# A change to a kernel

A Trainium2 kernel in raw Bass. Each change is traced through the code before it is run; then its result is given, and at the end why.

## The inputs

From the reference program:

~~~python
D_MODEL = 1024
BATCH = 1
SEQ = 512
DEPTH = 2
DEC_BATCH = 1
DEC_SEQ = 32
PAST_LEN = 256
CHUNK = 64
A_PAST_CHUNKS = 8
N_HEADS_A = 8
HEAD_DIM_A = 64
REL_MIN = -(CHUNK - 1)
REL_MAX = 2 * CHUNK
N_REL = REL_MAX - REL_MIN + 1
N_HEADS_B = 4
HEAD_K_B = 64
HEAD_V_B = 128
GATE_RANK = 16
GATE_NORM = 16.0
CONV_W = 31
D_FF = 4 * D_MODEL
N_AB_LAYERS = (DEPTH + 1) // 2
N_C_LAYERS = DEPTH // 2
EPS = 1e-6
WA = N_HEADS_A * HEAD_DIM_A
KB = N_HEADS_B * HEAD_K_B
VB = N_HEADS_B * HEAD_V_B
P_AB = 3 * WA + 2 * KB + 2 * VB + GATE_RANK
kernel_name = "chunk_band_gla_conformer_hybrid_step"
_drawn_inputs = setup_inputs
def setup_inputs(seed: int = 0) -> dict:
    key = jax.random.key(seed)
    ks = jax.random.split(key, 32)
    def nrm(k, shape, scale):
        return jax.random.normal(k, shape, jnp.float32) * scale
    la_len = min(A_PAST_CHUNKS * CHUNK, PAST_LEN)
    return {
        "x_prompt": nrm(ks[0], (BATCH, SEQ, D_MODEL), 1.0),
        "x_sample": nrm(ks[1], (DEC_BATCH, DEC_SEQ, D_MODEL), 1.0),
        "cache_a_k": nrm(ks[2], (N_AB_LAYERS, DEC_BATCH, la_len, N_HEADS_A, HEAD_DIM_A), 1.0),
        "cache_a_v": nrm(ks[3], (N_AB_LAYERS, DEC_BATCH, la_len, N_HEADS_A, HEAD_DIM_A), 1.0),
        "state_b": nrm(ks[4], (N_AB_LAYERS, DEC_BATCH, N_HEADS_B, HEAD_K_B, HEAD_V_B), 0.5),
        "cache_c": nrm(ks[5], (N_C_LAYERS, DEC_BATCH, CONV_W - 1, D_MODEL), 0.5),
        "norm_mix_g": 1.0 + nrm(ks[6], (DEPTH, D_MODEL), 0.02),
        "norm_ffn_g": 1.0 + nrm(ks[7], (DEPTH, D_MODEL), 0.02),
        "w_in_ab": nrm(ks[8], (N_AB_LAYERS, D_MODEL, P_AB), D_MODEL ** -0.5),
        "a_q_norm_g": 1.0 + nrm(ks[9], (N_AB_LAYERS, HEAD_DIM_A), 0.02),
        "a_k_norm_g": 1.0 + nrm(ks[10], (N_AB_LAYERS, HEAD_DIM_A), 0.02),
        "a_rel_bias": nrm(ks[11], (N_AB_LAYERS, N_HEADS_A, N_REL), 0.5),
        "b_gate_w_up": nrm(ks[12], (N_AB_LAYERS, GATE_RANK, KB), GATE_RANK ** -0.5),
        "b_gate_b": nrm(ks[13], (N_AB_LAYERS, KB), 0.1),
        "b_out_norm_g": 1.0 + nrm(ks[14], (N_AB_LAYERS, HEAD_V_B), 0.02),
        "w_out_ab": nrm(ks[15], (N_AB_LAYERS, D_MODEL, D_MODEL), D_MODEL ** -0.5),
        "c_w_pw1": nrm(ks[16], (N_C_LAYERS, D_MODEL, 2 * D_MODEL), D_MODEL ** -0.5),
        "c_b_pw1": nrm(ks[17], (N_C_LAYERS, 2 * D_MODEL), 0.02),
        "c_w_dw": nrm(ks[18], (N_C_LAYERS, CONV_W, D_MODEL), CONV_W ** -0.5),
        "c_b_dw": nrm(ks[19], (N_C_LAYERS, D_MODEL), 0.02),
        "c_ln_g": 1.0 + nrm(ks[20], (N_C_LAYERS, D_MODEL), 0.02),
        "c_ln_b": nrm(ks[21], (N_C_LAYERS, D_MODEL), 0.02),
        "c_w_pw2": nrm(ks[22], (N_C_LAYERS, D_MODEL, D_MODEL), D_MODEL ** -0.5),
        "c_b_pw2": nrm(ks[23], (N_C_LAYERS, D_MODEL), 0.02),
        "w_ffn_up": nrm(ks[24], (DEPTH, D_MODEL, D_FF), D_MODEL ** -0.5),
        "w_ffn_down": nrm(ks[25], (DEPTH, D_FF, D_MODEL), D_FF ** -0.5),
    }
def setup_inputs(seed=0):
    import zlib
    import numpy as np
    out = dict(_drawn_inputs(seed))
    spreads = {}
    factors = {'a_q_norm_g': 111.813,
     'b_out_norm_g': 16.531,
     'c_b_dw': 3.75,
     'c_ln_g': 141.157,
     'c_ln_b': 126.556,
     'c_b_pw2': 96.759,
     'norm_ffn_g': 5.043,
     'a_rel_bias': 4.889}
    for name, (base, spread) in spreads.items():
        noise = np.random.default_rng([zlib.crc32(name.encode()), seed]).standard_normal(out[name].shape)
        drawn = base * np.exp(spread * noise) if base else spread * noise
        out[name] = __import__('jax').numpy.asarray(drawn.astype(out[name].dtype))
    for name, factor in factors.items():
        out[name] = (out[name] * factor).astype(out[name].dtype)
    return out
~~~

## The kernel

This version passes the check below. Parts that the changes do not touch are left out, as marked.

~~~python
from contextlib import ExitStack
import concourse.bass as bass
from concourse import mybir
F32 = mybir.dt.float32
F32R = mybir.dt.float32r
ACT = mybir.ActivationFunctionType
ALU = mybir.AluOpType
AX = mybir.AxisListType
P = 128
D = 1024
KT = D // P
SEQ, DEC = 512, 32
TOK = SEQ + DEC
# ... lines 14 to 17 left out
HA, DA = 8, 64
HB, DKB, DVB = 4, 64, 128
PAST = 256
NREL = 192
RANK = 16
CONV = 31
PAD = CONV - 1
CW = SEQ + PAD + DEC + 2
PE_TAPS = 14
PAIRS = PE_TAPS // 2
LAST_PAIR = (PE_TAPS, PE_TAPS + 1)
CROSS = LAST_PAIR[1] + 1 - PAIRS
# ... lines 30 to 38 left out
X_MIX0, X_CAT, X_FFN0, X_MIX1, X_FFN1 = (8 * n for n in range(5))
V_MIX, V_FFN, V_B1, V_BDW, V_LNG, V_LNB, V_B2, V_GB, V_ON, V_QG, V_KG = 0, 16, 32, 48, 56, 64, 72, 80, 82, 83, 84
V_N = 85
# ... lines 42 to 48 left out
def hybrid_kernel(nc, x_prompt, x_sample, cache_a_k, cache_a_v, state_b, cache_c, norm_mix_g, norm_ffn_g,
# ... lines 50 to 56 left out
    def sem(name):
        return ctx.enter_context(nc.semaphore(name))
    resid = sb(ctx, "resid", [P, KT, TOK])
# ... lines 60 to 68 left out
    ident = sb(ctx, "ident", [P, P])
    ones = sb(ctx, "ones", [P, P])
# ... lines 71 to 73 left out
    vec_rows = sb(ctx, "vec_rows", [V_N, P])
    vecs = sb(ctx, "vecs", [P, V_N])
    g_qk = sb(ctx, "g_qk", [P, 8])
    eps = sb(ctx, "eps", [P, 1])
    w_dw = sb(ctx, "w_dw", [P, KT, CONV])
    dw_swap = sb(ctx, "dw_swap", [P, KT, CROSS])
    cc_T = sb(ctx, "cc_T", [P, KT, PAD])
# ... lines 81 to 88 left out
    no_use = sb(ctx, "no_use", [P, 1])
    with ExitStack() as over:
        x_h = sb(over, "x_h", [P, KT, TOK], F32R)
        x_l = sb(over, "x_l", [P, KT, TOK], F32R)
# ... lines 93 to 102 left out
    with ExitStack() as over:
        sb(over, "under_x", [P, 2, KT, TOK])
        with ExitStack() as mix:
            x_rows = sb(mix, "x_rows", [P, TT + 1, D])
            dw_rows = sb(mix, "dw_rows", [CONV, D])
            dw_cross = sb(mix, "dw_cross", [CROSS, D])
            cc_rows = sb(mix, "cc_rows", [PAD, D])
        with ExitStack() as mix:
            proj = sb(mix, "proj", [P, N_PROJ, TOK])
            lr = sb(mix, "lr", [RANK, TOK])
            with ExitStack() as part:
                qk_sq = sb(part, "qk_sq", [P, 8, TOK])
                wlr = sb(part, "wlr", [P, KT, RANK])
                wlr_h = sb(part, "wlr_h", [P, KT, P], F32R)
                wlr_l = sb(part, "wlr_l", [P, KT, P], F32R)
            with ExitStack() as part:
                bias = sb(part, "bias", [P, 4, 512])
                cv_rows = sb(part, "cv_rows", [P, 2, HA * DA])
# ... lines 121 to 135 left out
    ccn = [a[0:PAD].rearrange("p k t -> p (k t)")[:, 0:D] for a in (relu, relu2)]
# ... lines 137 to 142 left out
    last_rows = proj[0:HA, N_PROJ - 2:N_PROJ, :].rearrange("p a t -> p (a t)")
    rel, rel_u = last_rows[:, 0:NREL], last_rows[:, NREL:NREL + 640].rearrange("p (o n) -> p o n", o=1)
# ... lines 145 to 147 left out
    spare = resid[:].rearrange("p k t -> p (k t)")
    v_rows = spare[:, 0:(TT + 1) * HA * DA].rearrange("p (c n) -> p c n", n=HA * DA)
    ck_T = spare[:, 2560:2560 + 4 * PAST].rearrange("p (a t) -> p a t", t=PAST)
    resid_dram = nc.dram_tensor("resid_scratch", (P, KT * TOK), F32, kind="Internal").ap()
    ps = ctx.enter_context(nc.psum_tensor("ps", [P, 8, 512], F32))
    rel_dram = nc.dram_tensor("rel_scratch", (HA, 640), F32, kind="Internal").ap()
    def slot(m):
        return ps[:, 2 * m:2 * m + 2, 0:HALF]
    def flat(m):
        return ps[:, 2 * m:2 * m + 2, :].rearrange("p a b -> p (a b)")
# ... lines 158 to 162 left out
        return slice(c * P, c * P + (P if c < TT else DEC))
    def frames_back(c):
        return slice(TOK - frames(c).stop, TOK - frames(c).start)
    def width(c):
        return P if c < TT else DEC
    x_landed = [sem(f"x_landed{c}") for c in range(TT + 1)]
    gains_landed, rows_landed = sem("gains_landed"), sem("rows_landed")
# ... lines 170 to 176 stand in the diff
    vec_ready = sem("vec_ready")
    gemm_done = sem("gemm_done")
    slot_free = [sem("slot_free0"), sem("slot_free1")]
    sq_ready, sumsq_step, ms_ready, std_ready, rstd_ready = (sem(n) for n in (
        "sq_ready", "sumsq_step", "ms_ready", "std_ready", "rstd_ready"))
    xn_ready, xh_ready, xl_ready = sem("xn_ready"), sem("xh_ready"), sem("xl_ready")
    relu2_done, hidh_done, hidl_done = sem("relu2_done"), sem("hidh_done"), sem("hidl_done")
    wlr_hi, wlr_lo = sem("wlr_hi"), sem("wlr_lo")
    qk_sq_ready, qk_ms, qk_std, qk_norm = (sem(n) for n in ("qk_sq_ready", "qk_ms", "qk_std", "qk_norm"))
    resid_saved, resid_back = sem("resid_saved"), sem("resid_back")
    lev_ready = [sem("lev_ready0"), sem("lev_ready1")]
    rel_built, rel_stored, bias_landed, bias_ready = (sem(n) for n in (
        "rel_built", "rel_stored", "bias_landed", "bias_ready"))
    lr_done, lr_ready, gate_done, gate_abs, gate_min, gate_ln, bt_ready, eb_ready = (sem(n) for n in (
        "lr_done", "lr_ready", "gate_done", "gate_abs", "gate_min", "gate_ln", "bt_ready", "eb_ready"))
    rows_T = sem("rows_T")
    rows_out = [sem("rows_out_a"), sem("rows_out_v")]
    inverse_ready = sem("inverse_ready")
    silu_done, rows_made = sem("silu_done"), sem("rows_made")
    pair_zero, masks_ready, corners_ready = (sem(n) for n in ("pair_zero", "masks_ready", "corners_ready"))
    score_done, score_read, nmax_ready, exp_done, prob_ready, probT_done, probT_ready, o_done, o_copied = (
        sem(n) for n in ("score_done", "score_read", "nmax_ready", "exp_done", "prob_ready", "probT_done",
                         "probT_ready", "o_done", "o_copied"))
    lev_diff, lev_exp, kd_diff, kd_exp, kd_ready, kd_T, kd_rows_ready = (sem(n) for n in (
        "lev_diff", "lev_exp", "kd_diff", "kd_exp", "kd_ready", "kd_T", "kd_rows_ready"))
    pairs_done, picked, kv_done, state_ready, ob_done, ob_ready = (sem(n) for n in (
        "pairs_done", "picked", "kv_done", "state_ready", "ob_done", "ob_ready"))
    ob_sq, ob_gated, ob_ms, ob_std, ob_rstd, ob_spread, ob_cat = (sem(n) for n in (
        "ob_sq", "ob_gated", "ob_ms", "ob_std", "ob_rstd", "ob_spread", "ob_cat"))
    diag_ready, taps_done = sem("diag_ready"), sem("taps_done")
    glu_edges, conv_step, conv_ready, cvmean, cv_centred, cv_sq, cv_var, cv_std, cv_norm, cv_silu = (
        sem(n) for n in ("glu_edges", "conv_step", "conv_ready", "cvmean", "cv_centred", "cv_sq",
                         "cv_var", "cv_std", "cv_norm", "cv_silu"))
    cv_hi, cv_lo, swapped = sem("cv_hi"), sem("cv_lo"), [sem("swapped0"), sem("swapped1")]
    edges_T, edges_out = sem("edges_T"), sem("edges_out")
    y_ready, y_T, y_stage = sem("y_ready"), sem("y_T"), sem("y_stage")
    y_stored = [sem("y_stored0"), sem("y_stored1")]
    a_step, v_step, p_step = sem("a_step"), sem("v_step"), sem("p_step")
    stored = sem("stored")
    def sum_flat(n):
        return ps[:, 4 + 2 * n:6 + 2 * n, :].rearrange("p a b -> p (a b)")
    TURNS = 5 * HA // 2
# ... lines 219 to 245 left out
    CH = CW // 2
# ... lines 247 to 263 left out
    def _(sp):
# ... lines 265 to 268 left out
        def load_parameters():
            for at, n, src in ((V_B1, 16, as_rows(c_b_pw1)), (V_BDW, 8, as_rows(c_b_dw)), (V_LNG, 8, as_rows(c_ln_g)),
                               (V_LNB, 8, as_rows(c_ln_b)), (V_B2, 8, as_rows(c_b_pw2)), (V_GB, 2, as_rows(b_gate_b)),
                               (V_ON, 1, b_out_norm_g)):
                sp.dma_start(vec_rows[at:at + n, :], src).then_inc(rows_landed, 16)
            for at, src in ((V_QG, a_q_norm_g), (V_KG, a_k_norm_g)):
                for b in range(2):
                    sp.dma_start(vec_rows[at:at + 1, b * DA:(b + 1) * DA], src).then_inc(rows_landed, 16)
            sp.dma_start(wlr[:], w_view(w_in_ab[0])[:, :, N_PROJ * P:N_PROJ * P + RANK]).then_inc(rows_landed, 16)
            sp.dma_start(dw_rows[:], c_w_dw[0]).then_inc(rows_landed, 16)
            for h in range(2):
                to, of = (a.rearrange("t (k h c) -> t k h c", h=2, c=P // 2) for a in (
                    dw_cross[:], c_w_dw[0, PAIRS:PAIRS + CROSS]))
                sp.dma_start(to[:, :, h, :], of[:, :, 1 - h, :]).then_inc(rows_landed, 16)
            sp.dma_start(cc_rows[:], cache_c[0, 0]).then_inc(rows_landed, 16)
            sp.dma_start(gate_w[:], b_gate_w_up[0]).then_inc(rows_landed, 16)
            sp.dma_start(rel, a_rel_bias[0]).then_inc(rows_landed, 16)
            sp.dma_start(state_s[:], state_b[0, 0].rearrange("(a b) k v -> (b k) a v", b=2)).then_inc(rows_landed, 16)
# ... lines 287 to 296 left out
        def columns(w, at=0):
            v = w_view(w)
            return lambda n: v[:, :, bass.ds(n * 256 + at, 256)]
# ... lines 300 to 315 left out
            sp.dma_start(y_sample[0][:, k * P:(k + 1) * P], y_rows[0:DEC, k % 2, TT, :])\
                .then_inc(y_stored[k % 2], 16)
        for n in range(2):
            sp.wait_ge(y_stored[n], 32 * (KT // 2))
    @block.gpsimd
    def _(pool):
        steps = [0]
        def own(ins):
# ... lines 324 to 330 stand in the diff
        pool.memset(wlr_l[:].bitcast(F32), 0.0)
        pool.memset(mean_ha[:], 0.0)
        own(pool.memset(ident[:], 0.0))
        own(pool.affine_select(out=ident[:], in_=ident[:], compare_op=ALU.not_equal, fill=1.0, base=0,
                               pattern=[[-1, P]], channel_multiplier=1))
        own(pool.memset(mean_ha[0:DA, 0:DA], 1.0 / DA))
        pool.memset(mean_ha[DA:P, DA:P], 1.0 / DA).then_inc(consts, 1)
        pool.wait_ge(consts, 1)
# ... lines 339 to 354 left out
        own(pool.memset(masks[:], 0.0))
        for n, w in enumerate(levels()[2:]):
            second = masks[:, n, :].rearrange("p (a h c) -> p a h c", h=2, c=w)[:, :, 1, :]
            own(pool.memset(second, 1.0))
            own(pool.affine_select(out=second, in_=second, compare_op=ALU.is_ge, fill=0.0, base=0,
                                   pattern=[[-2 * w, P // (2 * w)], [0, w]], channel_multiplier=1))
            own(pool.affine_select(out=second, in_=second, compare_op=ALU.is_ge, fill=0.0, base=w - 1,
# ... lines 362 to 365 left out
        pool.wait_ge(xl_ready, KT)
        pool.dma_start(resid_dram, spare).then_inc(resid_saved, 16)
        pool.wait_ge(rel_built, 3)
        pool.dma_start(rel_dram, last_rows[:, NREL:NREL + 640]).then_inc(rel_stored, 16)
# ... lines 370 to 383 left out
        own(pool.memset(mean_row[:], 0.0))
# ... lines 385 to 412 left out
        pool.wait_ge(gemm_done, tile0(U_PW1))
        pool.memset(glu[:, :, 0:PAD], 0.0).then_inc(glu_edges, 1)
        pool.tensor_copy(glu[:, :, PAD + SEQ:PAD + SEQ + PAD], cc_T[:]).then_inc(glu_edges, 1)
        pool.memset(glu[:, :, FW - 2:FW], 0.0).then_inc(glu_edges, 1)
        pool.tensor_tensor(fold[:], ident[:, 0:P // 2], ident[:, P // 2:P], ALU.add).then_inc(glu_edges, 1)
        for m in range(KT):
            pool.wait_ge(slot_free[1], m + (tile0(U_PW1) // 2 + 1))
# ... lines 420 to 429 left out
    def _(act):
        steps = [0]
        def own(ins):
            ins.then_inc(a_step, 1)
            steps[0] += 1
            act.wait_ge(a_step, steps[0])
        for at, src in ((V_MIX, norm_mix_g), (V_FFN, norm_ffn_g)):
            act.dma_start(vec_rows[at:at + 16, :], as_rows(src)).then_inc(gains_landed, 16)
        def split_hi(u, i, d):
            s = d % 2
            act.wait_ge(w_landed[s], i * 16 + 16 * (u // 2 + d // 2 + 1))
            if not (u == 0 and isinstance(i, int) and i == 0 and d < 2):
                act.wait_ge(gemm_done, i * 2 * 2 + (tile0(u + d - 2) + 2))
            act.activation(w_h[s][:], w_raw[:, s], ACT.Copy).then_inc(w_hi, 1)
# ... lines 444 to 455 left out
        def square(n, k, parity, ready, at):
            act.wait_ge(ready, at)
# ... lines 458 to 460 left out
        def resid_tile(k):
            return resid[:, k, :] if isinstance(k, int) else \
                resid[:, bass.ds(k, 1), :].rearrange("p o t -> p (o t)")
        def hi_gain(x0, xh, k, gain, ready, at):
            act.wait_ge(ready, at)
            act.activation(xh[:, k, :] if isinstance(k, int) else
                           xh[:, bass.ds(k, 1), :].rearrange("p o t -> p (o t)"), resid_tile(k), ACT.Copy,
                           scale=vecs[:, bass.ds(k + gain, 1)]).then_inc(xh_ready, 1)
        def frame_std(n):
            act.wait_ge(ms_ready, n + 1)
            act.activation(halves(sumsq[:]), sum_ps(0), ACT.Sqrt, bias=eps[:, 0:1]).then_inc(std_ready, 1)
        act.wait_ge(consts, 1)
# ... lines 473 to 483 stand in the diff
                act.wait_ge(xn_ready, k + 1)
                act.activation(x_h[:, k, :], xn[:, k % 3, :], ACT.Copy).then_inc(xh_ready, 1)
        def square_qk(u, m):
            act.wait_ge(slot_free[m], tile0(u) // 2 + 1)
            act.activation(qk_sq[:, 2 * u + m, :], proj[:, 2 * u + m, :], ACT.Square).then_inc(qk_sq_ready, 1)
        def std_qk(t):
            act.wait_ge(qk_ms, t + 1)
            act.wait_ge(qk_norm, t + 2)
            act.activation(halves(sumsq[:]), sum_ps(t % 2), ACT.Sqrt, bias=eps[:, 0:1]).then_inc(qk_std, 1)
        def copy_rows(g):
# ... lines 494 to 497 left out
            act.activation(dst, src, ACT.Copy).then_inc(rows_out[0], 1)
        def gate_logs():
            for n in range(2):
                act.wait_ge(gate_done, n + 1)
                own(act.activation(halves(gl_a[:, n, :]), sum_ps(n), ACT.Abs, bias=vecs[:, V_GB + n:V_GB + n + 1]))
# ... lines 503 to 505 left out
        for u in range(U_ATT):
            if u == U_ATT - 1:
                for g in range(0, G_K, 2):
                    copy_rows(g)
            split_hi(0, 0, u + 1)
            if u == 0:
                frame_std(0)
            if 2 <= u < 6:
                std_qk(2 * u - 4)
                std_qk(2 * u - 3)
# ... lines 516 to 521 stand in the diff
        copy_rows(G_CK)
        def exp_scores(n):
            M, nk = width(block_of(n)), keys(n)
            act.wait_ge(nmax_ready, n + 1)
            p, b = prob[0:M, n % 4, 0:nk], n % 4
            act.activation(p, p, ACT.Exp, bias=small[0:M, 4 + b:5 + b], accum_out=small[0:M, 8 + b:9 + b])\
                .then_inc(exp_done, 1)
        def copy_probT(n):
# ... lines 530 to 534 left out
            ins = act.activation(prob_T[:, n % 2, 0:full], ps[:, 6, 0:full], ACT.Copy)
            if nk % P:
                ins = act.activation(prob_T[0:nk % P, n % 2, full:full + M], ps[0:nk % P, 6, full:full + M],
                                     ACT.Copy)
            ins.then_inc(probT_ready, 1)
        def copy_o(t):
            act.wait_ge(o_done, t + 1)
            act.activation(proj[:, T_Q + t // 5, frames_back(t % 5)], ps[:, 7, 0:width(t % 5)], ACT.Copy)\
# ... lines 543 to 575 left out
        for n in range(2):
            act.wait_ge(kd_T, n + 1)
            src = kd_bank(n)
            act.activation(kd_rows[:, 0:TT, n * P:(n + 1) * P], ps[:, src, :].rearrange("p (c f) -> p c f", f=P),
                           ACT.Copy)
            act.activation(kd_rows[0:DEC, TT, n * P:(n + 1) * P], kd_last(n), ACT.Copy)\
# ... lines 582 to 616 left out
        for k in range(KT):
# ... lines 618 to 630 left out
            act.activation(x_h[:, k, :], src, ACT.Copy).then_inc(xh_ready, 1)
        def squares_of(n, u0, gain=None):
            def evacuate(i, s):
                for m in range(2):
                    k, at = i * 4 + (2 * s + m), i * 2 + (tile0(u0 + s) // 2 + 1)
# ... lines 636 to 640 left out
        def hidden(layer, c, u0):
            base = 4 * 8 * layer + 8 * c
            def evacuate(i, s):
                for m in range(2):
                    act.wait_ge(slot_free[m], i * 2 + (tile0(u0 + s) // 2 + 1))
                    act.activation(relu2[:, m, :], relu[:, m, :], ACT.Square).then_inc(relu2_done, 1)
                    act.wait_ge(relu2_done, i * 4 + (base + 2 * s + m + 1))
                    act.activation(hid_h[c % 2][:, bass.ds(i * 4 + (2 * s + m), 1), :].rearrange("p o t -> p (o t)"),
                                   relu2[:, m, :], ACT.Copy).then_inc(hidh_done, 1)
# ... lines 650 to 661 left out
        def gate(i, s):
            m = i * 2 + s
            act.wait_ge(gemm_done, i * 4 + (tile0(U_PW1 + s) + 1))
            act.activation(halves(sig[:, s, :]), slot(0), ACT.Sigmoid,
                           bias=vecs[:, bass.ds(i * 2 + (V_B1 + 8 + s), 1)]).then_inc(slot_free[0], 1)
        def diagonals(i, s):
            m = i * 2 + s
            act.wait_ge(taps_done, m + 1)
            for pair in tap_pairs(m):
                for t, w, at in ((pair[0], w_dw, m * CONV + pair[0]), (pair[1], dw_swap, m * CROSS + (pair[1] - PAIRS))):
                    ins = act.activation(diag[:, s, t, :], fold[:], ACT.Identity,
                                         scale=w[:].rearrange("p k c -> p (k c)")[:, bass.ds(at, 1)])
# ... lines 674 to 687 left out
        act.activation(no_use[:], eps[:], ACT.Sqrt)
        def cv_deviation(c):
            act.wait_ge(cv_var, KT * (c + 1))
            act.activation(rstd[:, cv_half(c)], sum_ps(1, CH)[:, c, :], ACT.Sqrt, bias=eps[:, 0:1]).then_inc(cv_std, 1)
# ... lines 692 to 700 left out
        for j in range(2 * KT):
# ... lines 702 to 706 left out
            act.activation(xn[:, j % 3, cv_span(c)], src, ACT.Silu, scale=vecs[:, V_LNG + k:V_LNG + k + 1],
                           bias=vecs[:, V_LNB + k:V_LNB + k + 1]).then_inc(cv_silu, 1)
            act.wait_ge(cv_silu, j + 1)
            act.activation(x_h[:, k, cv_span(c)], xn[:, j % 3, cv_span(c)], ACT.Copy).then_inc(cv_hi, 1)
        phase(U_PW2, 4, squares_of(3, U_PW2, V_FFN + 8), ahead=True)
        def y_out(u):
            for i in range(2):
                for s in range(2):
                    if u + 2 * i + s + 1 < U_END:
                        split_hi(u, i, s + 1)
                    for m in range(2):
# ... lines 718 to 720 left out
                            act.wait_ge(y_stored[k % 2], 32 * (k // 2))
                        b = sum_flat(k % 2)
                        act.activation(y_rows[:, k % 2, 0:TT, :], b[:, 0:SEQ].rearrange("p (c f) -> p c f", f=P),
                                       ACT.Copy).then_inc(y_stage, 1)
                        act.activation(y_rows[0:DEC, k % 2, TT, :], b[0:DEC, 512:512 + P], ACT.Copy)\
                            .then_inc(y_stage, 1)
        act.wait_ge(stored, 16 * 8)
# ... lines 728 to 733 stand in the diff
        for k in range(KT):
            if k >= 2:
# ... lines 736 to 761 stand in the diff
            return ins
        def norm(n):
            pe.wait_ge(sumsq_step, 8 * (n + 1))
            mean_of(sum_ps(0), sumsq, mean_d).then_inc(ms_ready, 1)
        def tile(s, m, xh, xl, ready=None):
            for k in range(KT):
                if ready:
# ... lines 769 to 774 left out
            ins.then_inc(gemm_done, 1)
        def unit(u0, i, s, xh, xl, ready=None, between=None):
            pe.wait_ge(w_lo, i * 2 + (u0 + s + 1))
            for m in range(2):
                pe.wait_ge(slot_free[m], i * 2 + tile0(u0 + s) // 2)
                tile(s, m, xh, xl, ready if s == 0 and m == 0 else None)
                if between and m == 0:
                    between()
        def together(u0, s, xh, xl, ready):
            pe.wait_ge(w_lo, u0 + s + 1)
            for m in range(2):
                pe.wait_ge(slot_free[m], tile0(u0 + s) // 2)
            for k in range(KT):
                ready(k)
                for m in range(2):
                    w = slice(m * P, (m + 1) * P)
                    for q, (a, b) in enumerate(((w_h, xh), (w_h, xl), (w_l, xh))):
                        for t in range(2):
                            ins = pe.matmul(ps[:, 2 * m + t, 0:HALF], a[s][:, k, w], b[:, k, t * HALF:(t + 1) * HALF],
                                            start=(k == 0 and q == 0), stop=(k == KT - 1 and q == 2))
                    if k == KT - 1:
                        ins.then_inc(gemm_done, 1)
        def by_halves(u0, s, xh, xl, ready):
            pe.wait_ge(w_lo, u0 + s + 1)
            for m in range(2):
                pe.wait_ge(slot_free[m], tile0(u0 + s) // 2)
            for t in range(2):
                for k in range(KT):
                    ready(t, k)
                    for m in range(2):
# ... lines 805 to 808 left out
                        if t == 1 and k == KT - 1:
                            ins.then_inc(gemm_done, 1)
        def project(u0, units, xh, xl, x0=None, before=lambda i, s: None, after=lambda i, s: None, between=None):
            ready = None if x0 is None else (lambda k: pe.wait_ge(xl_ready, x0 + k + 1))
            if between:
                unit(u0, 0, 0, xh, xl, ready, between)
                unit(u0, 0, 1, xh, xl)
                ready = None
            with pe.Fori(1 if between else 0, units // 2) as i:
                for s in range(2):
# ... lines 819 to 827 stand in the diff
            mean_of(sum_ps(t % 2), qk_sq[:, t, :], mean_ha).then_inc(qk_ms, 1)
        def turn_rows(g):
            for n in range(4):
                if g < G_CK:
                    M, src = width(g % 5), proj[:, (T_V, T_K)[g // 5] + n, frames(g % 5)]
                elif g < G_VB:
                    f = 2 * (g - G_CK) + n // 2
                    M, src = P, ck_rows[:, n % 2, f * P:(f + 1) * P]
                else:
                    M, src = width(g - G_VB), proj[:, T_VB + n, frames(g - G_VB)]
                ins = pe.transpose(rows_group(g)[1][0:M, n * P:(n + 1) * P], src, ident[:])
            ins.then_inc(rows_T, 1)
        def low_rank():
            pe.wait_ge(wlr_lo, 1)
            pe.wait_ge(qk_std, 8)
            for k in range(KT):
                for q, (a, b) in enumerate(((wlr_h, x_h), (wlr_h, x_l), (wlr_l, x_h))):
# ... lines 845 to 850 left out
                if g >= 2:
                    pe.wait_ge(rows_out[g % 2], (g - 2) // 2 + 1)
                turn_rows(g)
        def gates():
            pe.wait_ge(qk_norm, 10)
            early_rows(G_K)
            pe.wait_ge(lr_ready, 1)
            pe.wait_ge(rows_out[0], 5)
# ... lines 859 to 867 stand in the diff
            unit(0, u // 2, u % 2, x_h, x_l)
        low_rank()
        pe.wait_ge(slot_free[1], tile0(6) // 2)
        early_rows(0)
        unit(0, (U_ATT - 1) // 2, 1, x_h, x_l, None, gates)
        pe.wait_ge(late_landed, 32)
        pe.wait_ge(gate_abs, 2)
# ... lines 875 to 877 left out
        def project_step(j):
# ... lines 879 to 881 left out
            if k == 0:
                pe.wait_ge(slot_free[m], tile0(u) // 2)
            for q, (a, b) in enumerate(((w_h, x_h), (w_h, x_l), (w_l, x_h))):
# ... lines 885 to 888 left out
            if k == KT - 1:
                ins.then_inc(gemm_done, 1)
        def scores(t):
# ... lines 892 to 895 left out
            for k, at, nk in parts:
                for e in range(2):
                    n, rows = 2 * t + e, slice(e * DA, (e + 1) * DA)
                    if at == 0 and n >= 2:
                        pe.wait_ge(score_read, n - 1)
                    ins = pe.matmul(ps[0:M, 4 + e, at:at + nk], proj[rows, T_Q + hp, frames_back(c)],
                                    k[rows, 0:nk], start=True, stop=True)
                    if at + nk == keys(n):
# ... lines 904 to 908 left out
        def turn(n):
# ... lines 910 to 913 left out
            for j, w in key_tiles(n):
                ins = pe.transpose(ps[0:w, 6, j * M:(j + 1) * M], prob[0:M, n % 4, j * P:j * P + w],
                                   ident[0:M, 0:M])
            ins.then_inc(probT_done, 1)
        def values(t):
# ... lines 919 to 924 left out
            for j, w in tiles:
                rows = v_rows[0:w, j, :] if c < TT else (cv_rows[:, j, :] if j < 2 else v_rows[0:w, TT, :])
                for e in range(2):
                    h = 2 * hp + e
                    ins = pe.matmul(ps[e * DA:(e + 1) * DA, 7, 0:M], rows[:, h * DA:(h + 1) * DA],
# ... lines 930 to 934 left out
        for t in range(TURNS + 2):
            steps = list(range(64 * t // TURNS, 64 * (t + 1) // TURNS)) if t < TURNS else []
            if t >= 2:
                turn(2 * t - 4)
                if t == TURNS:
                    pe.wait_ge(slot_free[0], tile0(U_OUT) // 2)
# ... lines 941 to 951 left out
            elif t > TURNS:
                pe.wait_ge(slot_free[1], tile0(U_OUT) // 2)
# ... lines 954 to 1041 left out
        def concat(k):
# ... lines 1043 to 1048 left out
            pe.wait_ge(xl_ready, X_CAT + k + 1)
# ... lines 1050 to 1072 left out
        def gated(i, d):
            s = d % 2
            pe.wait_ge(w_lo, i * 2 + (U_PW1 + d + 1))
            for m in range(2):
                pe.wait_ge(slot_free[m], i * 2 + tile0(U_PW1 + d) // 2)
                tile(s, m, x_h, x_l)
        def add_taps(i, d):
            m, s = i * 2 + d, d % 2
            pe.wait_ge(diag_ready, m + 1)
            pe.wait_ge(slot_free[1], m + (tile0(U_PW1) // 2 + 1))
# ... lines 1083 to 1086 left out
            for pair in pairs:
                for c in range(2):
                    for across in range(2):
                        for r in range(2):
                            rows, to = (slice(h * (P // 2), (h + 1) * (P // 2)) for h in (r, 1 - r if across else r))
                            tap = pair[across]
                            at = tap + c * CH
# ... lines 1094 to 1104 left out
        together(U_PW1, 0, x_h, x_l, lambda k: pe.wait_ge(xl_ready, X_MIX1 + k + 1))
# ... lines 1106 to 1115 left out
        pe.wait_ge(slot_free[0], tile0(U_PW2) // 2)
# ... lines 1117 to 1121 left out
        pe.wait_ge(slot_free[1], tile0(U_PW2) // 2)
# ... lines 1123 to 1130 left out
        for n in range(2):
            at = SEQ if n == 0 else SEQ + PAD + DEC
# ... lines 1133 to 1136 left out
        by_halves(U_PW2, 0, x_h, x_l, lambda t, k: pe.wait_ge(cv_lo, t * KT + k + 1))
# ... lines 1138 to 1141 left out
        def last_down(u, h, l):
# ... lines 1143 to 1150 left out
            for i in range(2):
                for s in range(2):
                    pe.wait_ge(w_lo, u + 2 * i + s + 1)
                    for m in range(2):
                        k = 4 * i + 2 * s + m
                        pe.wait_ge(slot_free[m], tile0(u + 2 * i + s) // 2)
# ... lines 1157 to 1162 left out
    def _(dve):
        steps = [0]
        def own(ins):
            ins.then_inc(v_step, 1)
            steps[0] += 1
            dve.wait_ge(v_step, steps[0])
# ... lines 1169 to 1173 left out
        dve.tensor_copy(vecs[:, 0:V_B1], ps[:, 4, 0:V_B1]).then_inc(gains_ready, 1)
        dve.wait_ge(gains_ready, 1)
        def split_lo(u, i, d):
            s = d % 2
            dve.wait_ge(w_hi, i * 2 + (u + d + 1))
            dve.tensor_tensor(w_l[s][:], w_raw[:, s], w_h[s][:].bitcast(F32), ALU.subtract).then_inc(w_lo, 1)
        def phase(u0, units, evacuate, first=None, ahead=None):
            if first or ahead:
                for s in range(2):
                    if s or not ahead:
                        split_lo(u0, 0, s + 1)
# ... lines 1185 to 1189 left out
            with dve.Fori(1 if first or ahead else 0, units // 2) as i:
                for s in range(2):
                    split_lo(u0, i, s + 1)
                    evacuate(i, s)
        def lo_gain(k, x0, xl, xh, gain):
            dve.wait_ge(xh_ready, k + (x0 + 1))
            r, l, h = at(resid, k), at(xl, k), at(xh, k).bitcast(F32)
            dve.scalar_tensor_tensor(out=l, in0=r, scalar=vecs[:, bass.ds(k + gain, 1)], in1=h,
                                     op0=ALU.mult, op1=ALU.subtract).then_inc(xl_ready, 1)
# ... lines 1199 to 1202 left out
        def lo(k, x0, src):
            dve.wait_ge(xh_ready, x0 + k + 1)
            dve.tensor_tensor(x_l[:, k, :], src, x_h[:, k, :].bitcast(F32), ALU.subtract).then_inc(xl_ready, 1)
        def norm(n, x0, gain):
            dve.wait_ge(std_ready, n + 1)
            own(dve.reciprocal(rstd[:, 0:TOK], sumsq[:]))
            for k in range(KT + 1):
                if k < KT:
                    if k >= 3:
                        dve.wait_ge(xl_ready, x0 + k - 2)
                    dve.scalar_tensor_tensor(out=xn[:, k % 3, :], in0=resid[:, k, :],
                                             scalar=vecs[:, gain + k:gain + k + 1], in1=rstd[:, 0:TOK],
                                             op0=ALU.mult, op1=ALU.mult).then_inc(xn_ready, 1)
                if k >= 1:
# ... lines 1217 to 1248 stand in the diff
            if u < 2:
                out = out[:, ::-1]
            if u == 6:
                dve.scalar_tensor_tensor(out=halves(out), in0=slot(m), scalar=DKB ** -0.5, in1=halves(r_tok),
                                         op0=ALU.mult, op1=ALU.mult).then_inc(slot_free[m], 1)
                return
            dve.tensor_tensor(halves(out), slot(m), halves(r_tok), ALU.mult).then_inc(slot_free[m], 1)
        def norm_qk(t):
# ... lines 1257 to 1259 left out
            dve.scalar_tensor_tensor(out=proj[:, t, :], in0=proj[:, t, :], scalar=g_qk[:, t:t + 1],
                                     in1=rstd[:, 0:TOK], op0=ALU.mult, op1=ALU.mult).then_inc(qk_norm, 1)
# ... lines 1262 to 1267 left out
        def low_rank():
            dve.wait_ge(lr_done, 1)
            dve.tensor_tensor(halves(lr[:]), ps[0:RANK, 4:6, 0:HALF], halves(r_tok)[0:RANK], ALU.mult)\
                .then_inc(lr_ready, 1)
        def gate_minima():
            for g in range(2):
                dve.wait_ge(gate_abs, g + 1)
                dve.tensor_scalar(halves(gl_b[:, g, :]), sum_ps(g), vecs[:, V_GB + g:V_GB + g + 1], 0.0, ALU.add,
                                  ALU.min).then_inc(gate_min, 1)
        for u in range(U_ATT):
# ... lines 1278 to 1281 left out
            split_lo(0, 0, u + 1)
            if u == 0:
                frame_scale(0)
            for m in range(2):
                if 2 <= u < 6:
                    norm_qk(2 * u - 4 + m)
                scaled(u, m)
                if u == U_ATT - 1 and m == 0:
# ... lines 1290 to 1295 stand in the diff
            M, nk = width(c), keys(n)
            first = 512 - nk
            dve.wait_ge(score_done, n + 1)
            if c == 0:
                dve.wait_ge(bias_ready, h + 1)
            if n >= 4:
                dve.wait_ge(probT_done, n - 3)
            b = n % 4
            dve.tensor_tensor_reduce(prob[0:M, b, 0:nk], ps[0:M, 4 + n % 2, 0:nk], bias[0:M, h % 4, first:first + nk],
                                     1.0, -3.0e38, ALU.add, ALU.max, small[0:M, b:b + 1]).then_inc(score_read, 1)
        def negated_max(n):
            M, b = width(block_of(n)), n % 4
            dve.wait_ge(score_read, n + 1)
            dve.tensor_scalar(small[0:M, 4 + b:5 + b], small[0:M, b:b + 1], -1.0, None, ALU.mult)\
# ... lines 1310 to 1314 left out
        def normalised(n):
            M, nk, b = width(block_of(n)), keys(n), n % 4
            dve.wait_ge(inverse_ready, n + 1)
            dve.tensor_scalar(prob[0:M, b, 0:nk], prob[0:M, b, 0:nk], small[0:M, 12 + b:13 + b], None, ALU.mult)\
# ... lines 1319 to 1324 left out
        def cumulated(g):
            dve.wait_ge(gate_min, g + 1)
            dve.wait_ge(gate_ln, 1)
            own(dve.tensor_tensor(gl_b[:, g, :], gl_b[:, g, :], gl_a[:, g, :], ALU.subtract))
            for c in range(TT + 1):
                dve.tensor_tensor_scan(bt[:, g, frames(c)], ones[:, 0:width(c)], gl_b[:, g, frames(c)], 0.0,
                                       ALU.mult, ALU.add).then_inc(bt_ready, 1)
        def kd_differences(g):
            for seg, w in ((slice(0, SEQ), P), (slice(SEQ, TOK), DEC)):
                b = bt[:, g, seg].rearrange("p (c t) -> p c t", t=w)
                ins = dve.tensor_tensor(kd[:, g, seg].rearrange("p (c t) -> p c t", t=w),
                                        b[:, :, w - 1:w].to_broadcast((P, (seg.stop - seg.start) // w, w)), b,
                                        ALU.subtract)
            ins.then_inc(kd_diff, 1)
        def decayed(g):
            dve.wait_ge(kd_exp, g + 1)
            dve.tensor_tensor(kd[:, g, :], kd[:, g, :], proj[:, T_KB + g, :], ALU.mult)
            dve.wait_ge(eb_ready, 1)
            dve.tensor_tensor(qe[:, g, :], proj[:, T_QB + g, :], eb[:, g, :], ALU.mult).then_inc(kd_ready, 1)
        def level_differences(g, group):
            for l in LEVELS[group]:
                w = levels()[l]
                z, b, _, _ = by_halves(g, l)
                ref = b[:, :, 0, w - 1:w].to_broadcast((P, z.shape[1], w))
                dve.tensor_tensor(z[:, :, 0, :], ref, b[:, :, 0, :], ALU.subtract)
                ins = dve.tensor_tensor(z[:, :, 1, :], b[:, :, 1, :], ref, ALU.subtract)
            ins.then_inc(lev_diff, 1)
        def level_products(g, group):
            dve.wait_ge(lev_exp, 3 * g + group + 1)
            for l in LEVELS[group]:
                z, _, k, q = by_halves(g, l)
                dve.tensor_tensor(z[:, :, 0, :], z[:, :, 0, :], k[:, :, 0, :], ALU.mult)
# ... lines 1357 to 1360 left out
        for t in range(TURNS + 2):
# ... lines 1362 to 1390 left out
            if 16 <= t < 19:
                if t == 16:
                    dve.wait_ge(gemm_done, tile0(11))
# ... lines 1394 to 1422 left out
        def new_state(m):
# ... lines 1424 to 1430 left out
            else:
                last = frames(c).stop - 1
                dve.scalar_tensor_tensor(out=st, in0=st, scalar=eb[b:b + DKB, h // 2, last:last + 1], in1=kv,
                                         op0=ALU.mult, op1=ALU.add).then_inc(state_ready, 1)
        def gated_ob(h):
# ... lines 1436 to 1438 left out
            dve.scalar_tensor_tensor(out=o, in0=o, scalar=vecs[:, V_ON:V_ON + 1], in1=proj[:, T_GB + h, :],
                                     op0=ALU.mult, op1=ALU.mult).then_inc(ob_gated, 1)
# ... lines 1441 to 1458 left out
        for h in range(HB + 1):
            if h < HB:
                dve.wait_ge(ob_spread, h + 1)
                o = halves(proj[:, T_VB + h, :])
                dve.tensor_tensor(o, sum_ps(1 - h % 2), o, ALU.mult).then_inc(ob_cat, 1)
# ... lines 1464 to 1466 left out
        def add_resid(u0, bias_at=None, x0=None, gain=None):
            def evacuate(i, s):
                for m in range(2):
                    k = i * 4 + (2 * s + m)
                    dve.wait_ge(gemm_done, i * 4 + (tile0(u0 + s) + m + 1))
                    r = halves(at(resid, k))
                    if bias_at is None:
                        dve.tensor_tensor(r, slot(m), r, ALU.add).then_inc(slot_free[m], 1)
                    else:
                        dve.scalar_tensor_tensor(out=r, in0=slot(m), scalar=vecs[:, bass.ds(k + bias_at, 1)], in1=r,
                                                 op0=ALU.add, op1=ALU.add).then_inc(slot_free[m], 1)
# ... lines 1478 to 1481 left out
        def hidden(layer, c, u0):
            base = 32 * layer + 8 * c
            def evacuate(i, s):
                for m in range(2):
                    t = i * 4 + (2 * s + m)
                    dve.wait_ge(gemm_done, i * 4 + (tile0(u0 + s) + m + 1))
                    dve.wait_ge(hidl_done, t + base + 1)
                    dve.scalar_tensor_tensor(out=halves(relu[:, m, :]), in0=slot(m), scalar=0.0, in1=halves(r_tok),
                                             op0=ALU.max, op1=ALU.mult).then_inc(slot_free[m], 1)
                    dve.wait_ge(hidh_done, t + (base + 1))
                    dve.tensor_tensor(at(hid_l[c % 2], t), relu2[:, m, :], at(hid_h[c % 2], t).bitcast(F32),
                                      ALU.subtract).then_inc(hidl_done, 1)
# ... lines 1494 to 1508 left out
        def gated_frames(i, s):
            m = i * 2 + s
            dve.wait_ge(slot_free[0], m + (tile0(U_PW1) // 2 + 1))
            dve.wait_ge(gemm_done, i * 4 + (tile0(U_PW1 + s) + 2))
# ... lines 1513 to 1520 left out
            ins.then_inc(slot_free[1], 1)
        def taps_of(m):
            return range(2 * len(tap_pairs(m)), CONV)
        def conv_taps(i, s):
            m = i * 2 + s
            dve.wait_ge(slot_free[1], m + (tile0(U_PW1) // 2 + 1))
# ... lines 1527 to 1585 left out
        for j in range(2 * KT):
            dve.wait_ge(cv_hi, j + 1)
            l, src, h = (a[:, n, cv_span(j // KT)] for a, n in ((x_l, j % KT), (xn, j % 3), (x_h, j % KT)))
            dve.tensor_tensor(l, src, h.bitcast(F32), ALU.subtract).then_inc(cv_lo, 1)
# ... lines 1590 to 1595 left out
        def edges():
            for n in range(2):
                dve.wait_ge(edges_T, n + 1)
                dve.tensor_copy(ccn[n], flat(2 + n)[0:PAD, :]).then_inc(edges_out, 1)
        phase(U_PW2, 4, add_resid(U_PW2, V_B2, X_FFN1, V_FFN + 8), ahead=edges)
        def y_out(u):
            for i in range(2):
                for s in range(2):
                    if u + 2 * i + s + 1 < U_END:
                        split_lo(u, i, s + 1)
                    for m in range(2):
                        k = 4 * i + 2 * s + m
                        dve.wait_ge(gemm_done, tile0(u + 2 * i + s) + m + 1)
# ... lines 1609 to 1613 left out
                        dve.engine_nop().then_inc(slot_free[m], 1)
# ... lines 1615 to 1644 left out
~~~

## The check

Each version is built for the chip and then run in the instruction-level simulator with its race detector on. The run must end, and the outputs must be finite and agree with the reference within bounds. A version can fail by a data race, a semaphore race, a deadlock, NaN or inf, wrong values, a read of memory that it has not written, or a refusal by the build. The simulator fills memory that was never written with NaN and refuses most reads of bytes that still belong to an earlier tile. The race detector takes semaphore waits and drains, with what follows from them, as order. Queue order serves between TensorE's matmuls and transposes, except in the row-tile case below; on another engine it does not order a compute instruction's write after an earlier compute instruction's read, whatever the distance. It also counts as data races, when nothing orders them, two engines on one PSUM bank and 32-partition quadrant, reads included; two matmuls from different row tiles of one tiling mode into one bank and quadrant; and two Pool instructions in which different Q7 cores both read or both write the same 16 partitions, the cores being counted from each operand's start partition. A wait on an engine's compute instruction covers its earlier compute instructions. Most reads of SBUF or PSUM bytes last written under another tensor's name are refused, padding included.

## Change 1, to the kernel above

~~~diff
--- before.py
+++ after.py
@@ -170,7 +170,7 @@
     late_landed = sem("late_landed")
     w_landed = [sem("w_landed0"), sem("w_landed1")]
     w_hi, w_lo = sem("w_hi"), sem("w_lo")
-    consts = sem("consts")
+    consts, ones_ready = sem("consts"), sem("ones_ready")
     gains_T, gains_ready = sem("gains_T"), sem("gains_ready")
     r_ready = sem("r_ready")
     vec_T = sem("vec_T")
@@ -324,7 +324,7 @@
             ins.then_inc(p_step, 1)
             steps[0] += 1
             pool.wait_ge(p_step, steps[0])
-        pool.memset(ones[:], 1.0)
+        pool.memset(ones[:], 1.0).then_inc(ones_ready, 1)
         pool.memset(mean_d[:], 1.0 / D)
         pool.memset(eps[:], EPS)
         pool.memset(wlr_h[:].bitcast(F32), 0.0)
@@ -473,11 +473,10 @@
         act.wait_ge(gains_ready, 1)
         for k in range(KT):
             hi_gain(0, x_h, k, V_MIX, slot_free[k % 2], k // 2 + 1)
-            if k == 3:
+            if k == 1:
                 split_hi(0, 0, 0)
             square(0, k, k % 2, slot_free[k % 2], k // 2 + 1)
-        act.wait_ge(vec_ready, 1)
-        act.activation(wlr_h[:, :, 0:RANK], wlr[:], ACT.Copy).then_inc(wlr_hi, 1)
+        act.activation(no_use[:], eps[:], ACT.Sqrt)
         def norm(n, x0):
             frame_std(n)
             for k in range(KT):
@@ -516,6 +515,9 @@
             if u < 4:
                 square_qk(u, 0)
                 square_qk(u, 1)
+            if u == 0:
+                act.wait_ge(vec_ready, 1)
+                act.activation(wlr_h[:, :, 0:RANK], wlr[:], ACT.Copy).then_inc(wlr_hi, 1)
         copy_rows(6)
         copy_rows(8)
         gate_logs()
@@ -728,6 +730,12 @@
         ffn(1, U_FFN1, y_out)
     @block.tensor
     def _(pe):
+        def keep_clock(n, bank):
+            any_bits = ones[:].bitcast(mybir.dt.bfloat16)
+            for _ in range(n):
+                pe.matmul(ps[:, bank, 0:2 * P], any_bits[:, 0:P], any_bits, start=True, stop=True)
+        pe.wait_ge(ones_ready, 1)
+        keep_clock(16, 6)
         pe.wait_ge(gains_landed, 32)
         pe.wait_ge(consts, 1)
         pe.transpose(ps[:, 4, 0:V_B1], vec_rows[0:V_B1, :], ident[0:V_B1, 0:V_B1]).then_inc(gains_T, 1)
@@ -736,26 +744,12 @@
                 pe.wait_ge(slot_free[k % 2], k // 2)
             for c in range(TT + 1):
                 if k == 0:
+                    keep_clock((0, 14, 6, 2, 2)[c], 6)
                     pe.wait_ge(x_landed[c], 16)
                 M = width(c)
                 ins = pe.transpose(flat(k % 2)[:, c * P:c * P + M], x_rows[0:M, c, k * P:(k + 1) * P],
                                    ident[0:M, 0:M])
             ins.then_inc(gemm_done, 1)
-        pe.wait_ge(rows_landed, 16 * 19)
-        pe.transpose(ps[:, 7, 0:V_N], vec_rows[:], ident[0:V_N, 0:V_N]).then_inc(vec_T, 1)
-        for k in range(KT):
-            ins = pe.transpose(ps[:, 5, k * CONV:(k + 1) * CONV], dw_rows[:, k * P:(k + 1) * P], ident[0:CONV, 0:CONV])
-        for k in range(KT):
-            at = KT * CONV + k * CROSS
-            ins = pe.transpose(ps[:, 5, at:at + CROSS], dw_cross[:, k * P:(k + 1) * P], ident[0:CROSS, 0:CROSS])
-        ins.then_inc(vec_T, 1)
-        for k in range(KT):
-            ins = pe.transpose(ps[:, 6, k * PAD:(k + 1) * PAD], cc_rows[:, k * P:(k + 1) * P], ident[0:PAD, 0:PAD])
-        ins.then_inc(vec_T, 1)
-        def keep_clock(n, bank):
-            any_bits = ones[:].bitcast(mybir.dt.bfloat16)
-            for _ in range(n):
-                pe.matmul(ps[:, bank, 0:2 * P], any_bits[:, 0:P], any_bits, start=True, stop=True)
         def mean_of(dst, src, w, n=HALF, start=True, stop=True):
             for a in range(2):
                 ins = pe.matmul(dst[:, a, :], w[:], src[:, a * n:(a + 1) * n], start=start, stop=stop)
@@ -819,9 +813,18 @@
                     before(i, s)
                     unit(u0, i, s, xh, xl, ready)
                     after(i, s)
-        def mean_square():
-            pe.wait_ge(vec_ready, 1)
-            norm(0)
+        def parameters():
+            pe.wait_ge(rows_landed, 16 * 19)
+            pe.transpose(ps[:, 7, 0:V_N], vec_rows[:], ident[0:V_N, 0:V_N]).then_inc(vec_T, 1)
+            for k in range(KT):
+                ins = pe.transpose(ps[:, 7, P + k * CONV:P + (k + 1) * CONV], dw_rows[:, k * P:(k + 1) * P], ident[0:CONV, 0:CONV])
+            for k in range(KT):
+                at = P + KT * CONV + k * CROSS
+                ins = pe.transpose(ps[:, 7, at:at + CROSS], dw_cross[:, k * P:(k + 1) * P], ident[0:CROSS, 0:CROSS])
+            ins.then_inc(vec_T, 1)
+            for k in range(KT):
+                ins = pe.transpose(ps[:, 6, k * PAD:(k + 1) * PAD], cc_rows[:, k * P:(k + 1) * P], ident[0:PAD, 0:PAD])
+            ins.then_inc(vec_T, 1)
         def qk_mean(t):
             pe.wait_ge(qk_sq_ready, t + 1)
             pe.wait_ge(qk_norm, t + 1)
@@ -859,9 +862,15 @@
             pe.wait_ge(rows_out[1], 5)
             for n in range(2):
                 mean_of(sum_ps(n), lr, gate_w[:, n * P:(n + 1) * P]).then_inc(gate_done, 1)
-        x_ready = lambda k: pe.wait_ge(xl_ready, X_MIX0 + k + 1)
-        unit(0, 0, 0, x_h, x_l, x_ready, mean_square)
+        def x_ready(k):
+            if k == KT - 1:
+                norm(0)
+            pe.wait_ge(xl_ready, X_MIX0 + k + 1)
+        together(0, 0, x_h, x_l, x_ready)
+        parameters()
         for u in range(1, U_ATT - 1):
+            if u == 2:
+                pe.wait_ge(vec_ready, 1)
             if 2 <= u < 6:
                 qk_mean(2 * u - 4)
                 qk_mean(2 * u - 3)
@@ -1217,32 +1226,32 @@
                     lo(k - 1, x0, xn[:, (k - 1) % 3, :])
         def at(tensor, t):
             return tensor[:, t, :] if isinstance(t, int) else tensor[:, bass.ds(t, 1), :].rearrange("p o t -> p (o t)")
-        for k in range(KT + 1):
-            if k < KT:
-                dve.wait_ge(gemm_done, k + 1)
-                dve.tensor_copy(resid[:, k, :], flat(k % 2)[:, 0:TOK]).then_inc(slot_free[k % 2], 1)
-            if k == 5:
-                split_lo(0, 0, 0)
-            if k:
-                dve.wait_ge(slot_free[(k - 1) % 2], (k + 1) // 2)
-                lo_gain(k - 1, X_MIX0, x_l, x_h, V_MIX)
-        dve.wait_ge(vec_T, 1)
-        own(dve.tensor_copy(vecs[:, V_B1:V_N], ps[:, 7, V_B1:V_N]))
-        for k in range(4):
-            dve.tensor_scalar(g_qk[:, k:k + 1], vecs[:, V_QG:V_QG + 1], DA ** -0.5, None, ALU.mult)
-            dve.tensor_copy(g_qk[:, 4 + k:5 + k], vecs[:, V_KG:V_KG + 1])
-        dve.wait_ge(vec_T, 2)
-        dve.tensor_copy(w_dw[:].rearrange("p k c -> p (k c)"), ps[:, 5, 0:KT * CONV])
-        dve.tensor_copy(dw_swap[:].rearrange("p k c -> p (k c)"), ps[:, 5, KT * CONV:KT * (CONV + CROSS)])
-        dve.wait_ge(vec_T, 3)
-        dve.tensor_copy(cc_T[:].rearrange("p k c -> p (k c)"), ps[:, 6, 0:KT * PAD]).then_inc(vec_ready, 1)
-        near = 384 + NREL - 1
-        dve.tensor_copy(rel_u[:, 0, 0:383], rel[:, NREL - 1:NREL].to_broadcast((HA, 383))).then_inc(rel_built, 1)
-        dve.tensor_copy(rel_u[:, 0, 383:near], rel[:, ::-1]).then_inc(rel_built, 1)
-        dve.tensor_copy(rel_u[:, 0, near:640], rel[:, 0:1].to_broadcast((HA, 640 - near))).then_inc(rel_built, 1)
-        dve.wait_ge(wlr_hi, 1)
-        dve.tensor_tensor(wlr_l[:, :, 0:RANK], wlr[:], wlr_h[:, :, 0:RANK].bitcast(F32), ALU.subtract)\
-            .then_inc(wlr_lo, 1)
+        for k in range(KT):
+            dve.wait_ge(gemm_done, k + 1)
+            dve.tensor_copy(resid[:, k, :], flat(k % 2)[:, 0:TOK]).then_inc(slot_free[k % 2], 1)
+        split_lo(0, 0, 0)
+        for k in range(KT):
+            dve.wait_ge(slot_free[k % 2], k // 2 + 1)
+            lo_gain(k, X_MIX0, x_l, x_h, V_MIX)
+        def parameters():
+            dve.wait_ge(vec_T, 1)
+            own(dve.tensor_copy(vecs[:, V_B1:V_N], ps[:, 7, V_B1:V_N]))
+            for k in range(4):
+                dve.tensor_scalar(g_qk[:, k:k + 1], vecs[:, V_QG:V_QG + 1], DA ** -0.5, None, ALU.mult)
+                dve.tensor_copy(g_qk[:, 4 + k:5 + k], vecs[:, V_KG:V_KG + 1])
+            dve.wait_ge(vec_T, 2)
+            dve.tensor_copy(w_dw[:].rearrange("p k c -> p (k c)"), ps[:, 7, P:P + KT * CONV])
+            dve.tensor_copy(dw_swap[:].rearrange("p k c -> p (k c)"), ps[:, 7, P + KT * CONV:P + KT * (CONV + CROSS)])
+            dve.wait_ge(vec_T, 3)
+            dve.tensor_copy(cc_T[:].rearrange("p k c -> p (k c)"), ps[:, 6, 0:KT * PAD]).then_inc(vec_ready, 1)
+            near = 384 + NREL - 1
+            dve.tensor_copy(rel_u[:, 0, 0:383], rel[:, NREL - 1:NREL].to_broadcast((HA, 383))).then_inc(rel_built, 1)
+            dve.tensor_copy(rel_u[:, 0, 383:near], rel[:, ::-1]).then_inc(rel_built, 1)
+            dve.tensor_copy(rel_u[:, 0, near:640], rel[:, 0:1].to_broadcast((HA, 640 - near))).then_inc(rel_built, 1)
+        def low_rank_weights():
+            dve.wait_ge(wlr_hi, 1)
+            dve.tensor_tensor(wlr_l[:, :, 0:RANK], wlr[:], wlr_h[:, :, 0:RANK].bitcast(F32), ALU.subtract)\
+                .then_inc(wlr_lo, 1)
         def scaled(u, m):
             dve.wait_ge(gemm_done, tile0(u) + m + 1)
             out = proj[:, 2 * u + m, :]
@@ -1290,6 +1299,10 @@
                     for g in (5, 7, 9):
                         copy_rows(g)
                     gate_minima()
+            if u == 0:
+                parameters()
+            if u == 1:
+                low_rank_weights()
         copy_rows(G_CK + 1)
         def biased(n):
             h, c = head(n), block_of(n)
~~~

### Trace

1. The diff, hunk by hunk.
- Semaphores: adds `ones_ready`.
- Pool: `memset(ones)` now increments `ones_ready`.
- ACT prologue: `split_hi(0, 0, 0)` moves from k=3 to k=1. The wlr_h copy and its `vec_ready` wait leave, and a Sqrt from `eps` into `no_use` enters.
- ACT unit loop: the wlr_h copy returns at the end of u=0, behind `vec_ready`.
- PE start: `keep_clock` is defined early; 16 matmuls go into bank 6 behind `ones_ready`.
- PE x transposes: `keep_clock` with 0, 14, 6, 2, 2 matmuls at k=0, in bank 6. The parameter transposes and the old `keep_clock` leave.
- PE `parameters()`: vec_rows goes to bank 7, dw_rows and dw_cross now also to bank 7 from column 128 (before: bank 5), and cc_rows to bank 6.
- PE first unit: `together(0, 0, ...)` replaces `unit`, with `norm(0)` at k=7; then `parameters()`; `vec_ready` is waited on at u=2.
- DVE: copies to `resid` first, then `split_lo(0,0,0)`, then all `lo_gain`. Parameter copies become `parameters()` reading banks 7, 7 and 6; `low_rank_weights()` is new.
- DVE unit loop: `parameters()` at the end of u=0, `low_rank_weights()` at the end of u=1.

2. Is `ones` written before the first matmul reads it? PE has `pe.wait_ge(ones_ready, 1)` and Pool's memset of `ones` carries that increment. As bf16, the view is [128, 256]; 1.0 in fp32 splits into 0x3F80 and 0x0000, both finite. The output is 256 fp32 columns, half of bank 6. No one reads these sums. The read is ordered and the values are harmless.

3. ACT's new `act.activation(no_use[:], eps[:], ACT.Sqrt)`: `eps` is set by Pool before the memset that increments `consts`, and ACT waited with `act.wait_ge(consts, 1)`. The later write of `no_use` at line 674 lies behind many round trips, such as `std_ready` to DVE, then `slot_free` back to ACT. Order holds.

4. Can the early part stall? The DVE copy for k waits `gemm_done` k+1; PE at k≥2 waits `slot_free[k % 2]` ≥ k//2, which the copy of k-2 gives. ACT at k=0 waits `slot_free[0]` ≥ 1, at k=1 `slot_free[1]` ≥ 1, then `w_landed[0]` ≥ 16, a DMA. DVE's eight copies do not need ACT's activations. `split_lo(0,0,0)` waits `w_hi` ≥ 1, given after ACT's k=1. `lo_gain(7)` waits `slot_free[1]` ≥ 4 and `xh_ready` ≥ 8, both reached. No cycle.

5. `together(0, 0, ...)`: it waits `w_lo` ≥ 1. Eight x tiles precede unit 0, giving a `slot_free` threshold of 4 per slot, and the copies give 4 each. Its four groups go to banks 0, 1, 2 and 3, each opened at k=0, q=0 and closed at k=7, q=2. At k=7 `norm(0)` needs `sumsq_step` ≥ 8, fed by ACT's eight squares; those precede ACT's other waits. It writes `sum_ps(0)`, banks 4 and 5, so no open group loses its bits. Bank 4 held the gains, read by DVE before `gains_ready`; PE's later `w_lo` wait on DVE covers that read.

6. Overlay: `scaled(0, m)` writes proj tiles 0 and 1, bytes 0 to 4352 per partition. `x_rows` takes 5·1024·4 = 20480 bytes at the same start, with `dw_rows`, `dw_cross` and `cc_rows` behind it. Tiles 0 and 1 therefore touch only x_rows, whose transposes were finished before the copies. DVE reaches tile 9 (bytes 19584 to 21760) at u=4, after its own `dve.wait_ge(vec_T, 3)`. The row sources stay intact for `parameters()`.

7. Column bounds in bank 7: vectors take 0 to 84, dw takes 128 to 128+8·31 = 376, and CROSS = 16-7 = 9, so dw_cross ends at 376+72 = 448. All fits in 512. The contraction heights 85, 31 and 9 all start at partition 0, so these are not separate row tiles.

8. Do PE and DVE meet in bank 7? PE issues `pe.transpose(ps[:, 7, 0:V_N], ...).then_inc(vec_T, 1)` and next, without any wait, the eight `pe.transpose(ps[:, 7, P + k * CONV:...], dw_rows...)` and the eight dw_cross transposes, ending in the second `vec_T`. DVE does `dve.wait_ge(vec_T, 1)` and reads `ps[:, 7, V_B1:V_N]` on all 128 partitions. At value 1, only the first transpose is ordered before that read. The 16 following writes hit the same bank in all four quadrants.

9. Could something else order them? DVE arrives at `parameters()` after `scaled(0, 1)`, which waits `gemm_done` at unit 0's second tile; PE raised that before its own `parameters()`, so it covers none of the dw transposes. `dve.wait_ge(vec_T, 2)` stands after the read and after `own(...)`. In the other direction PE's next waits on DVE are in u=1 through `w_lo` and `slot_free` and at u=2 through `vec_ready`, all after the dw transposes. DVE's read is thus unordered with them. Disjoint columns do not help: the Trainium skill's PSUM page states that two engines on one bank and 32-partition quadrant collide whatever the address. Before, the dw transposes were in bank 5, so the vec read of bank 7 had no such partner.

10. The remaining places. DVE's dw reads follow `vec_T` 2, and the later PE writes go to bank 6, so they are clear of bank 7. The cc read of bank 6 follows `vec_T` 3; unit 1 uses only slots 0 to 3, and `qk_mean` at u=2 follows `vec_ready`. ACT's wlr_h copy waits `vec_ready`, behind PE's `rows_landed` wait, and `wlr_hi` then feeds DVE at u=1, ahead of PE's `wlr_lo` wait. Pool's `rel_built` ≥ 3 is met at the end of u=0. No cycle appears among these.

11. Weighing: the one fault found is the bank 7 overlap of DVE's vector read with PE's dw transposes. It exists on every schedule as a missing order, although by timing DVE may arrive after PE is finished. A detector that takes only waits as order should report it. Values would probably be right otherwise, and no hang or build refusal is in sight. The forecast is a PSUM bank race.

Verdict before the run: it fails with a data race (chance of passing: 6 in 100).

### Result

The version failed with a data race.

~~~text
PsumBankConflict: PSUM bank conflict (core 0): DVE READ(ps) and the earlier PE WRITE(ps) both use PSUM bank 7, partitions 0-31, and nothing orders them: the earlier instruction is PE instruction #196 and engine DVE is only synchronized with PE instructions through #180.
Prior Instruction I-3258 :  PE Matmult out=[dt.float32@ps_set+4023:[[4096, 128], [1, 9]]] in=[dt.float32@ident_set:[[128, 9], [1, 9]], dt.float32@dw_cross_set+896:[[1024, 9], [1, 128]]] start_tensor_calc=True stop_tensor_calc=True is_transpose=True tile_size=(32, 128) tile_position=(0, 0)  update:S[vec_T]++1
Current Instruction I-11852 : DVE TensorCopy wait:S[vec_T]>=1 out=[dt.float32@vecs_set+32:[[85, 128], [1, 53]]] in=[dt.float32@ps_set+3616:[[4096, 128], [1, 53]]]  update:S[v_step]++1
~~~

## Trying a fix

Step 8 found this. PE #180 is the `vec_rows` transpose; #196, sixteen later, is the last `dw_cross` one: 4023 = 7·512 + 376 + 63. DVE's read at 3616 waits only for `vec_T` 1. That first wait must count the second increment, after which PE leaves bank 7.

~~~diff
--- before.py
+++ after.py
@@ -1235,5 +1235,5 @@
             lo_gain(k, X_MIX0, x_l, x_h, V_MIX)
         def parameters():
-            dve.wait_ge(vec_T, 1)
+            dve.wait_ge(vec_T, 2)
             own(dve.tensor_copy(vecs[:, V_B1:V_N], ps[:, 7, V_B1:V_N]))
             for k in range(4):
~~~

With `vec_T` 2 the read of `vecs` follows all 17 transposes into bank 7, and the `cc_rows` transposes go to bank 6. PE reaches the second increment without waiting on DVE's parameter copies, so no cycle arises. The third increment is ordered after the two counted ones. The later `vec_T` 2 wait becomes redundant. The remaining risk is a fault hidden behind this one, in the moved parameter work or in lines left out. Chance of passing: 87 in 100.

The patched version passed the check.

The run confirms that the first wait's value was the fault and that nothing hid behind it; the patched version was not run on a chip. The patch cures the fault and keeps the whole change. It gives up the overlap of DVE's vector copies with the 16 dw transposes. "That first wait must count the second increment" is too strong: a PE wait for DVE's read before those transposes would order it too. The try's "the read of `vecs`" is the copy's read of `ps`; `vecs` is what it writes. No other place needs mending.

## Why change 1 failed

The deciding rule, given by the stated check and by the Trainium skill's PSUM page, is that two engines may not use one bank and 32-partition quadrant unordered, even at disjoint columns. Before the change the dw transposes went to bank 5, so a wait for the `vec_rows` transpose alone was enough. On a chip an actual overlap raises `PSUM_COLLISION` and can corrupt the read; whether the timing meets there is not run.

The trace in hindsight. The forecast was right, and steps 8 and 9 decided it; both hold. Some side remarks elsewhere do not. Step 10 says that unit 1 uses "slots 0 to 3": it uses slots 0 and 1, which are banks 0 to 3, and that is why bank 6 is clear. Its remark that the later PE writes go to bank 6 holds for the `cc_rows` transposes only: from u=2 on `qk_mean` also uses `sum_ps(1)`, banks 6 and 7, and PE's `vec_ready` wait orders those writes after DVE's parameter reads. Step 3 places the later write of `no_use` at line 674, while the printed one follows the left-out lines 674 to 687. Step 5 says that ACT's squares precede its other waits, but `split_hi(0, 0, 0)` at k=1 waits on `w_landed[0]` before seven of them; that is a DMA wait and makes no cycle. The patched version keeps the moved transposes, `together`, the early `keep_clock` and the overlay order, so its pass bears out the conclusions of steps 2 to 6 and step 10 for the simulator. Step 3 rested in part on left-out lines for the later life of `no_use`, and step 6 on left-out lines for the overlay.

To carry over. When transposes are moved into a PSUM bank that another engine reads, check that every write to that bank and quadrant is ordered before or after the read, not only the write of the columns it reads. Where nothing holds the later writes back until the read is done, the reader's semaphore value has to cover them too.
